# A change to a kernel

A Trainium2 kernel in Tile. Each change is traced through the code before it is run; then its result is given, and at the end why.

## The inputs

From the reference program:

~~~python
D_MODEL = 1024
BATCH = 1
SEQ = 1024
DEPTH = 2
N_EVEN = (DEPTH + 1) // 2
N_ODD = DEPTH // 2
SSD_HEADS = 16
SSD_HEAD_DIM = 64
SSD_INNER = SSD_HEADS * SSD_HEAD_DIM
SSD_GROUPS = 4
SSD_STATE = 128
SSD_CONV = 4
SSD_CONV_PAD = (2, 1)
SSD_CHUNK = 128
SSD_XBC = SSD_INNER + 2 * SSD_GROUPS * SSD_STATE
SC_WIDTH = 1024
SC_CONV = 3
MLA_HEADS = 8
MLA_Q_RANK = 256
MLA_KV_RANK = 128
MLA_NOPE = 64
MLA_ROPE = 32
MLA_V = 64
MLA_WIDTH = MLA_HEADS * MLA_V
ROPE_THETA = 10000.0
ATTN_BLOCK = 128
ATTN_SCALE = (MLA_NOPE + MLA_ROPE) ** -0.5
POOL_WINDOWS = (2, 4, 8, 16)
POOL_GROUP = 128
POOL_WIDTH = POOL_GROUP * len(POOL_WINDOWS)
EPS = 1e-5
ALPHA = (2 * DEPTH) ** 0.25
BETA = (8 * DEPTH) ** -0.25
EVEN_SIZES = (SSD_INNER, SSD_XBC, 2 * SSD_HEADS, SC_WIDTH, SC_WIDTH, SC_WIDTH, SC_WIDTH)
ODD_SIZES = (MLA_Q_RANK, MLA_KV_RANK, MLA_ROPE, MLA_WIDTH, POOL_WIDTH, POOL_WIDTH)
EVEN_PROJ = sum(EVEN_SIZES)
ODD_PROJ = sum(ODD_SIZES)
EVEN_OUT = SSD_INNER + SC_WIDTH
~~~

The reference program's inputs, by name, type and shape:

~~~text
x: float32 [1, 1024, 1024]
positions: int32 [1, 1024]
ev_w_in: float32 [1, 1024, 7200]
ev_conv_w: float32 [1, 4, 2048]
ev_conv_b: float32 [1, 2048]
ev_a_log: float32 [1, 2, 16]
ev_dt_bias: float32 [1, 2, 16]
ev_d_skip: float32 [1, 2, 16]
ev_norm_g: float32 [1, 1024]
ev_sc_conv_w: float32 [1, 3, 1024]
ev_w_out: float32 [1, 2048, 1024]
ev_ln_g: float32 [1, 1024]
ev_ln_b: float32 [1, 1024]
od_w_in: float32 [1, 1024, 1952]
od_q_norm_g: float32 [1, 256]
od_w_uq: float32 [1, 256, 768]
od_kv_norm_g: float32 [1, 128]
od_w_ukv: float32 [1, 128, 1024]
od_pool_w: float32 [1, 4, 128, 128]
od_pool_scale: float32 [1, 512]
od_w_out: float32 [1, 1024, 1024]
od_ln_g: float32 [1, 1024]
od_ln_b: float32 [1, 1024]
~~~

## The kernel

This version passes the check below. Parts that the changes do not touch are left out, as marked.

~~~python
from contextlib import ExitStack
import numpy as np
import concourse.bass as bass
import concourse.tile as tile
from concourse import mybir
from concourse._compat import with_exitstack
F32 = mybir.dt.float32
F32R = mybir.dt.float32r
I32 = mybir.dt.int32
AF = mybir.ActivationFunctionType
ALU = mybir.AluOpType
AX = mybir.AxisListType
PSUM = bass.MemoryType.PSUM
DRAM = bass.MemoryType.DRAM
P = 128
S = 1024
D = 1024
KD = D // P
HALF = 512
NB = S // P
G = 4
# ... lines 22 to 27 left out
NEG = np.float32(-1e30)
def col_range(key):
    kd = key[0]
    if kd == "X":
        return 1024 + 128 * key[1]
    if kd == "B":
        return 2048 + 128 * key[1]
    if kd == "C":
        return 2560 + 128 * key[1]
    if kd == "br":
        return 3104 + 1024 * key[1] + 128 * key[2]
    raise KeyError(key)
def wtile(inputs, key):
    kd = key[0]
    w0 = np.asarray(inputs["ev_w_in"])[0]
    if kd == "Z":
        t = w0[512 * key[2]:512 * key[2] + 512, 256 * key[1]:256 * key[1] + 256]
        return t.reshape(4, P, 256).transpose(1, 0, 2).reshape(P, 1024)
    if kd == "O":
        return np.asarray(inputs["ev_w_out"])[0][128 * key[1]:128 * key[1] + 128]
    if kd == "I":
        t = np.asarray(inputs["od_w_in"])[0][:, key[1]:key[1] + 128]
    else:
        c = col_range(key)
        t = w0[:, c:c + 128]
    return t.reshape(KD, P, P).transpose(1, 0, 2).reshape(P, 1024)
# ... lines 54 to 59 left out
L1_ORDER = "t0 l2 t1 l3 t2 l4 t3 l5 m0 l6 m1 l7".split()
YB_AT = (0, 1, 2, 3, 4, 5, 6, 7)
X_AT = (10, 11, 12, 13)
WOB, WOI, WOG, PI, NV, LA = 2, 3, 1, 1, 0, 2
T4B, T2B, CVB, RAWB, E2B = 1, 6, 3, 3, 4
def main_plan():
    ops = []
    queue = []
    def tile_steps(key):
        return [("fm", key, kk) for kk in range(KD)]
    def to_front(keys):
        n = 0
        while n < len(queue) and queue[n][2] != 0:
            n += 1
        queue[n:n] = [s for key in keys for s in tile_steps(key)]
    def pull(n):
        for _ in range(min(n, len(queue))):
            ops.append(queue.pop(0))
    for key in (("B", 0), ("C", 0), ("X", 0), ("X", 1)):
        queue += tile_steps(key)
    pull(8)
    ops.append(("dt",))
    pull(len(queue))
    for j in range(J0):
        for q in BR_ORDER:
            queue += tile_steps(("br", q, j))
    for g in range(G):
        ops.append(("z0", g))
# ... lines 88 to 94 stand in the diff
            if i > 0:
                ops.append(("p2s", g, C2[i - 1]))
        ops.append(("p2s", g, C2[-1]))
        ops.append(("p2b", g))
        if g + 1 < G:
            to_front([("X", 2 * g + 2), ("X", 2 * g + 3), ("B", g + 1), ("C", g + 1)])
        ops.append(("p3f", g, C3[0]))
        pull(FC)
        for i, c in enumerate(C3):
            if i + 1 < NB:
                ops.append(("p3f", g, C3[i + 1]))
            if g == G - 1 and i == 2:
                ops.append(("tp", 0))
            if g == G - 1 and i == NB - 1:
                ops.append(("tp", 1))
            pull(F3)
            ops.append(("p3b", g, c))
        while any(s[1][0] in ("B", "C", "X") for s in queue):
            pull(1)
    ops.append(("end",))
    ops.append(("tp", 2))
    pull(4)
    ops.append(("tp", 3))
    pull(4)
    ops += [("sw", 0, i) for i in range(SW_N)]
    pull(len(queue))
    ops.append(("sw", 1, 0))
    for n in range(NP):
        for i in range(7):
            ops.append(("sp", n, i))
            if n + 1 < NP and 0 < i + 1 < SW_N:
                ops.append(("sw", n + 1, i + 1))
        if n + 2 < NP:
            ops.append(("sw", n + 2, 0))
        if n in YA_P:
            ops.append(("ya", YA_P.index(n)))
    for c in range(len(YA_P), NB):
        ops.append(("ya", c))
    return ops
SW_N = 6
YA_P = (1, 2)
PAIRS = [p for j in range(J0, 8) for p in ((("br", 1, j), ("br", 2, j)), (("br", 3, j), ("br", 0, j)))]
NP = len(PAIRS)
ODD_ORDER = [c for j in range(4) for c in (928 + 128 * j, 1440 + 128 * j)] + [416 + 128 * j for j in range(4)]
# ... lines 139 to 145 stand in the diff
    seq += [("O", kk) for h in range(2) for kk in range(2 * KD)]
    seq += [("I", c) for c in ODD_ORDER]
# ... lines 148 to 157 stand in the diff
    w = f("ev_w_in")[0]
    w1 = f("od_w_in")[0]
    tiles = [wtile(inputs, key) for key in weight_index()]
    vec = np.zeros((P, V_N), x.dtype)
    cw = f("ev_conv_w")[0]
    vec[:, V_CONVW:V_CONVW + 64] = cw.reshape(4, 16, P).transpose(2, 1, 0).reshape(P, 64)
    vec[:, V_CONVB:V_CONVB + 16] = f("ev_conv_b")[0].reshape(16, P).T
    vec[:, V_SCW:V_SCW + 24] = f("ev_sc_conv_w")[0].reshape(3, 8, P).transpose(2, 1, 0).reshape(P, 24)
    vec[:, V_NG:V_NG + 8] = f("ev_norm_g")[0].reshape(8, P).T
# ... lines 167 to 173 stand in the diff
    consts = np.concatenate([ident, up, up.T, NEG * (1 - up), NEG * (1 - up.T)], axis=1)
    inv = np.zeros((4, 16), np.float32)
    for gi, win in enumerate(POOL_W):
        for e in range(16):
            pos = e if e < 8 else S - 16 + e
            lo, hi = max(pos - win // 2, 0), min(pos + win - win // 2, S)
            inv[gi, e] = np.float32(1.0) / np.float32(hi - lo)
    wukv = f("od_w_ukv")[0].reshape(P, 8, 128)
    return {
        "x": c(x.reshape(NB, P, D)),
        "xT": c(x.reshape(2, HALF, KD, P).transpose(0, 3, 2, 1)),
        "pos": c(f("positions")[0].reshape(NB, P).T),
        "wt": c(np.stack(tiles)),
        "wdt": c(w[:, 3072:3104].reshape(KD, P, 32).transpose(1, 0, 2)),
        "vec": vec,
# ... lines 189 to 194 stand in the diff
        "w1t": c(w1[:, :416].reshape(KD, P, 416).transpose(1, 0, 2)),
        "wuq": c(f("od_w_uq")[0].reshape(2, P, 768).transpose(1, 0, 2)),
        "wuk": c(wukv[:, :, :64].reshape(P, 512)),
        "wuv": c(wukv[:, :, 64:].reshape(P, 512)),
        "pw": c(f("od_pool_w")[0].transpose(1, 0, 2)),
        "wo1": c(f("od_w_out")[0].reshape(KD, P, 1024).transpose(1, 0, 2)),
    }
INV_FREQ = np.array([np.float32(10000.0) ** np.float32(-i / 16.0) for i in range(16)], np.float32)
def fl(ap):
    return ap.rearrange("p a b -> p (a b)")
def bc_last(ap, n):
    s = list(ap.shape)
    return ap.unsqueeze(len(s)).broadcast_to(s + [n])
def bc_mid(ap, axis, n):
    s = list(ap.shape)
    return ap.unsqueeze(axis).broadcast_to(s[:axis] + [n] + s[axis:])
class Weights:
    def __init__(self, k, pool, ahead=1):
        self.k, self.pool, self.ahead = k, pool, ahead
        self.seq, self.idx = weight_seq(), weight_index()
        self.limit = self.seq.index(("O", 0))
        self.loaded = self.done = self.used = 0
        self.raw, self.out = {}, {}
    def load(self, upto):
        while self.loaded < min(upto, self.limit):
            i = self.loaded
            raw = self.pool.tile([P, 1024], F32, name="wraw", tag="wraw", bufs=RAWB)
            self.last = self.k.nc.sync.dma_start(out=raw, in_=self.k.a["wt"][self.idx[self.seq[i]]]).ins
            self.raw[i] = raw
            self.loaded += 1
    def split(self, upto):
        nc = self.k.nc
        while self.done < min(upto, self.limit):
            i = self.done
            self.load(i + 1)
            raw = self.raw.pop(i)
            hi = self.pool.tile([P, 1024], F32R, name="whi", tag="whi", bufs=3)
            lo = self.pool.tile([P, 1024], F32R, name="wlo", tag="wlo", bufs=3)
            nc.scalar.copy(out=hi, in_=raw)
            nc.vector.tensor_tensor(out=lo, in0=raw, in1=hi.bitcast(F32), op=ALU.subtract)
            self.out[i] = (hi, lo)
            self.done += 1
            self.load(i + 2)
    def release(self):
        self.limit = len(self.seq)
        self.split(self.used + 1 + self.ahead)
    def get(self, key):
        i = self.used
        assert self.seq[i] == key, (self.seq[i], key)
        self.split(i + 1 + self.ahead)
        self.used += 1
        return self.out.pop(i)
class K:
    pass
def setup(k):
    nc, tc, ctx, a = k.nc, k.tc, k.ctx, k.a
    k.const = ctx.enter_context(tc.tile_pool(name="const", bufs=1))
    k.big = ctx.enter_context(tc.tile_pool(name="big", bufs=8))
    k.dram = ctx.enter_context(tc.tile_pool(name="dr", bufs=1, space=DRAM))
    cs = k.const.tile([P, 640], F32, name="consts")
    k.ident, k.up, k.lo = (cs[:, 128 * i:128 * i + 128] for i in range(3))
    k.mask = view(cs[:, 384:640], 2)
    k.vec = k.const.tile([P, V_N], F32, name="vec")
    def load_consts():
        nc.sync.dma_start(out=k.vec, in_=a["vec"])
        nc.sync.dma_start(out=cs, in_=a["consts"])
# ... lines 261 to 264 left out
    k.pa = ctx.enter_context(tc.tile_pool(name="psa", bufs=2, space=PSUM))
    k.pb = ctx.enter_context(tc.tile_pool(name="psb", bufs=4, space=PSUM))
def big(k, name):
    return k.big.tile([P, 4096], F32R, name=name, tag="big")
def view(t, n):
    return t.rearrange("p (a b) -> p a b", a=n)
def cody(v, bits):
    out, rest = [], v
    for b in bits:
        m, e = np.frexp(rest)
        q = np.round(m * 2.0 ** b) / 2.0 ** b * 2.0 ** int(e)
        out.append(float(q))
        rest -= q
    out.append(float(np.float32(rest)))
    return out
def rope_tables(k, tmp):
    nc, a = k.nc, k.a
    V = nc.vector
# ... lines 283 to 285 left out
    nc.sync.dma_start(out=posi, in_=a["pos"])
    invf = k.const.tile([P, 16], F32, name="invf")
    nc.sync.dma_start(out=invf, in_=a["invf"].partition_broadcast(P))
    posf = k.const.tile([P, NB], F32, name="posf")
    V.tensor_copy(out=posf, in_=posi)
    rest = t("ang")
    V.tensor_tensor(out=view(rest, NB), in0=bc_last(posf, 16), in1=bc_mid(invf, 1, NB), op=ALU.mult)
# ... lines 293 to 297 left out
        V.tensor_scalar(out=nn, in0=v, scalar1=float(1.0 / two_pi), scalar2=mag, op0=ALU.mult, op1=ALU.add)
        V.tensor_scalar(out=nn, in0=nn, scalar1=mag, scalar2=None, op0=ALU.subtract)
    nn = t("rnn")
    for i, sh in enumerate((18, 6, None)):
        if sh is not None:
# ... lines 303 to 308 left out
            for cc in cody(c - two_pi if c > np.pi else c, (9, 10)):
                q = t("rq")
                V.tensor_scalar(out=q, in0=top, scalar1=2.0 ** -sh, scalar2=cc, op0=ALU.mult, op1=ALU.mult)
                terms.append(q)
# ... lines 313 to 316 left out
        V.scalar_tensor_tensor(out=ph, in0=nn, scalar=-P1, in1=ph, op0=ALU.mult, op1=ALU.add)
# ... lines 318 to 329 left out
        V.scalar_tensor_tensor(out=acc, in0=nn, scalar=-pc, in1=acc, op0=ALU.mult, op1=ALU.add)
    lim = 3.1415925
    V.tensor_scalar(out=acc, in0=acc, scalar1=lim, scalar2=-lim, op0=ALU.min, op1=ALU.max)
    V.scalar_tensor_tensor(out=nn, in0=acc, scalar=-1.0, in1=acc, op0=ALU.mult, op1=ALU.max)
    V.tensor_scalar(out=nn, in0=nn, scalar1=-1.0, scalar2=float(np.float32(np.pi / 2)), op0=ALU.mult, op1=ALU.add)
    nc.scalar.activation(out=k.sin2[:, :, 16:32], in_=view(acc, NB), func=AF.Sin)
    nc.scalar.activation(out=k.cos2[:, :, 0:16], in_=view(nn, NB), func=AF.Sin)
    V.tensor_copy(out=k.cos2[:, :, 16:32], in_=k.cos2[:, :, 0:16])
    V.tensor_scalar(out=k.sin2[:, :, 0:16], in0=k.sin2[:, :, 16:32], scalar1=-1.0, scalar2=None, op0=ALU.mult)
def mm3(nc, out, shi, slo, mhi, mlo, start, stop):
    nc.tensor.matmul(out, shi, mhi, start=start, stop=False)
    nc.tensor.matmul(out, shi, mlo, start=False, stop=False)
    nc.tensor.matmul(out, slo, mhi, start=False, stop=stop)
def mm6(nc, outs, shi, slo, mhis, mlos, start, stop):
    for out, mhi, mlo in zip(outs, mhis, mlos):
        nc.tensor.matmul(out, shi, mhi, start=start, stop=False)
        nc.tensor.matmul(out, shi, mlo, start=False, stop=False)
    for out, mhi in zip(outs, mhis):
# ... lines 348 to 359 stand in the diff
    nc.sync.dma_start(out=alog, in_=a["alog"].partition_broadcast(P))
    dsk = tp.tile([P, 32], F32, name="dsk")
    nc.sync.dma_start(out=dsk, in_=a["dsk"].partition_broadcast(P))
    k.dsum = sp.tile([P, 16], F32, name="dsum")
# ... lines 364 to 377 stand in the diff
    V.reciprocal(out=s, in_=s)
    V.tensor_tensor(out=s, in0=s, in1=e, op=ALU.mult)
    V.tensor_tensor(out=s2, in0=s, in1=s, op=ALU.mult)
    V.tensor_scalar(out=p, in0=s2, scalar1=1.0 / 17.0, scalar2=None, op0=ALU.mult)
    for j in range(7, 0, -1):
        V.scalar_tensor_tensor(out=p, in0=p, scalar=1.0 / (2 * j + 1), in1=s2, op0=ALU.add, op1=ALU.mult)
    V.scalar_tensor_tensor(out=p, in0=p, scalar=1.0, in1=s, op0=ALU.add, op1=ALU.mult)
    V.tensor_scalar(out=X, in0=X, scalar1=0.0, scalar2=None, op0=ALU.max)
    dt = t("dt")
    V.scalar_tensor_tensor(out=dt, in0=p, scalar=2.0, in1=X, op0=ALU.mult, op1=ALU.add)
    da = t("da")
    V.scalar_tensor_tensor(out=view(da, NB), in0=view(dt, NB), scalar=-1.0, in1=bc_mid(aexp, 1, NB), op0=ALU.mult, op1=ALU.mult)
    ones = tp.tile([P, P], F32, name="ones")
    nc.vector.memset(ones, 1.0)
    cp = k.pb.tile([P, 512], F32, name="cps", tag="pb")
# ... lines 393 to 402 left out
    nc.scalar.copy(out=k.cs, in_=cp[:, 0:256])
# ... lines 404 to 406 left out
    V.tensor_tensor(out=dec, in0=cp[:, 256:512], in1=k.cs, op=ALU.subtract)
    nc.scalar.activation(out=dec, in_=dec, func=AF.Exp)
    V.tensor_scalar(out=dt, in0=dt, scalar1=0.25, scalar2=None, op0=ALU.mult)
    V.tensor_tensor(out=k.dw, in0=dec, in1=dt, op=ALU.mult)
    V.tensor_scalar(out=dt, in0=dt, scalar1=1e-37, scalar2=None, op0=ALU.max)
    nc.scalar.activation(out=dt, in_=dt, func=AF.Ln)
    V.tensor_tensor(out=k.eb, in0=dt, in1=k.cs, op=ALU.subtract)
    k.crow = k.dram.tile([NB, 2, 16 * P], F32, name="crow")
    rowT = big(k, "rowT").bitcast(F32)[:32, 0:NB * P].rearrange("p (c l) -> p c l", c=NB)
    for q in range(2):
        rp = k.pb.tile([P, 512], F32, name="rps", tag="pb")
        for c in range(4):
            nc.tensor.transpose(out=rp[:32, P * c:P * c + P], in_=k.cs[:, 32 * (4 * q + c):32 * (4 * q + c) + 32], identity=k.ident)
        nc.scalar.copy(out=fl(rowT[:, 4 * q:4 * q + 4]), in_=rp[:32])
    nc.sync.dma_start(out=k.crow.rearrange("c d (h l) -> (d h) c l", l=P), in_=rowT)
def split(nc, hi, lo, src, lo_eng, scale=None):
    if scale is None:
        nc.scalar.copy(out=hi, in_=src)
        lo_eng.tensor_tensor(out=lo, in0=src, in1=hi.bitcast(F32), op=ALU.subtract)
    else:
        nc.scalar.mul(out=hi, in_=src, mul=scale)
        nc.vector.scalar_tensor_tensor(out=lo, in0=src, scalar=scale, in1=hi.bitcast(F32), op0=ALU.mult, op1=ALU.subtract)
def layer0_main(k):
    nc, tc, a = k.nc, k.tc, k.a
    V, A, GP, PE = nc.vector, nc.scalar, nc.gpsimd, nc.tensor
    W = k.W
    k.x1d = k.dram.tile([NB, P, D], F32, name="x1d")
    k.yad = k.dram.tile([NB, P, D], F32, name="yad")
    k.ybd = k.dram.tile([NB, P, S], F32, name="ybd")
    bctx, sctx = ExitStack(), ExitStack()
    cvp = bctx.enter_context(tc.tile_pool(name="cvp", bufs=1))
    k.dts_pool = sctx.enter_context(tc.tile_pool(name="dts", bufs=1))
    dctx = ExitStack()
    dtp = dctx.enter_context(tc.tile_pool(name="dtt", bufs=1))
    wdt = dtp.tile([P, 256], F32, name="dtraw")
    nc.sync.dma_start(out=wdt, in_=a["wdt"].rearrange("p k f -> p (k f)"))
    xs = [[big(k, f"x{h}{q}").rearrange("p (s a t) -> p s a t", s=2, a=4) for q in range(2)] for h in range(2)]
# ... lines 444 to 480 stand in the diff
    def t4(name):
        return cvp.tile([P, S], F32, name=name, tag="t4", bufs=T4B)
    def t2(name, dt=F32):
        return tp.tile([P, 512], dt, name=name, tag="t2", bufs=T2B)
    def cv(name):
        return cvp.tile([P, 512], F32, name=name, tag="cv", bufs=CVB)
    def t1(name, dt=F32):
        return tp.tile([P, 256], dt, name=name, tag="t1", bufs=4)
    groups = [dict() for _ in range(G)]
    def conv_half(ps, idx, dst, h):
        w = lambda j: k.vec[:, V_CONVW + 4 * idx + j:V_CONVW + 4 * idx + j + 1]
        lo = HALF * h
        acc = cv("cacc")
        A.activation(out=acc, in_=ps[:, lo:lo + HALF], func=AF.Identity, bias=k.vec[:, V_CONVB + idx:V_CONVB + idx + 1], scale=w(2))
        for j, sh in ((1, -1), (0, -2), (3, 1)):
            a0 = -sh if h == 0 and sh < 0 else 0
            a1 = HALF - sh if h == 1 and sh > 0 else HALF
            V.scalar_tensor_tensor(out=acc[:, a0:a1], in0=ps[:, lo + a0 + sh:lo + a1 + sh], scalar=w(j), in1=acc[:, a0:a1], op0=ALU.mult, op1=ALU.add)
        th = cv("cth")
        A.activation(out=th, in_=acc, func=AF.Tanh, scale=0.5)
        if dst is None:
            dst = acc
        V.scalar_tensor_tensor(out=dst, in0=th, scalar=1.0, in1=acc, op0=ALU.add, op1=ALU.mult)
        return dst
    br = {}
    def br_conv(u, j):
        hs = [slice(0, HALF), slice(HALF, S)]
        w = lambda i: k.vec[:, V_SCW + 3 * j + i:V_SCW + 3 * j + i + 1]
        br["a"] = []
        for h in range(2):
            acc = cvp.tile([P, 512], F32, name="bra", tag="bra", bufs=2)
            A.mul(out=acc, in_=u[:, hs[h]], mul=w(1))
            for i, sh in ((0, -1), (2, 1)):
                a0 = 1 if h == 0 and sh < 0 else 0
                a1 = HALF - 1 if h == 1 and sh > 0 else HALF
                lo = HALF * h + sh
                V.scalar_tensor_tensor(out=acc[:, a0:a1], in0=u[:, lo + a0:lo + a1], scalar=w(i), in1=acc[:, a0:a1], op0=ALU.mult, op1=ALU.add)
            br["a"].append(acc)
    def fm_finish(key, ps):
        kd = key[0]
        if kd == "X":
            g, j = key[1] // 2, key[1] % 2
            st = groups[g]
            if j == 0 and "xfm" not in st:
                st["xfm"] = view(big(k, "xfm").bitcast(F32), 4)
            for h in range(2):
                conv_half(ps, key[1], st["xfm"][:, j, HALF * h:HALF * h + HALF], h)
        elif kd in ("B", "C"):
            g, q = key[1], "BC".index(kd)
            st = groups[g]
            if "xfm" not in st:
                st["xfm"] = view(big(k, "xfm").bitcast(F32), 4)
            for h in range(2):
                conv_half(ps, 8 + 4 * q + g, st["xfm"][:, 2 + q, HALF * h:HALF * h + HALF], h)
        else:
            q, j = key[1], key[2]
            hs = [slice(0, HALF), slice(HALF, S)]
            if q == 1:
                br["u"] = t4("bru")
                A.copy(out=br["u"], in_=ps)
# ... lines 541 to 547 left out
            else:
                for h in range(2):
                    th = cv("brt")
                    A.activation(out=th, in_=ps[:, hs[h]], func=AF.Tanh, scale=0.5)
                    V.scalar_tensor_tensor(out=th, in0=th, scalar=1.0, in1=ps[:, hs[h]], op0=ALU.add, op1=ALU.mult)
                    acc = br["a"][h]
                    GP.tensor_tensor(out=acc, in0=acc, in1=th, op=ALU.mult)
                    nc.sync.dma_start(out=k.ybd[j, :, hs[h]], in_=acc)
    live = {}
    def op_fm(key, kk):
        if kk == 0:
            live[key] = (W.get(key), k.pa.tile([P, 1024], F32, name="gps", tag="pa"))
        (whi, wlo), ps = live[key]
        wh, wl = view(whi, KD), view(wlo, KD)
        mm6(nc, halves(ps), wh[:, kk, :], wl[:, kk, :], *zip(*(xhl(h, kk) for h in range(2))), kk == 0, kk == KD - 1)
        if kk == KD - 1:
            del live[key]
# ... lines 565 to 573 stand in the diff
    def op_z(g, c):
        st = groups[g]
        h, o = c // 4, (c % 4) * P
        ps = k.pb.tile([P, 512], F32, name="zps", tag="pb")[:, 0:256]
        for kk in range(KD):
            wh, wl = st["zw"][kk // 4]
            mm3(nc, ps, *(t[:, o:o + P] for t in xhl(h, kk)), view(wh, 4)[:, kk % 4, :], view(wl, 4)[:, kk % 4, :], kk == 0, kk == KD - 1)
        zt = t1("zt")
        A.activation(out=zt, in_=ps, func=AF.Tanh, scale=0.5)
        V.scalar_tensor_tensor(out=st["zs"][:, c, :], in0=zt, scalar=1.0, in1=ps, op0=ALU.add, op1=ALU.mult)
    def s_cols(c):
        return slice(256 if c == NB - 1 else 0, 256 if c == 0 else 512)
    def h_cols(c):
        return slice(256 if c == 0 else 0, 256 if c == NB - 1 else 512)
    def dirs(cols):
        return slice(cols.start // 256, cols.stop // 256)
    def op_p2(g, c):
        st = groups[g]
        g4 = slice(4 * g, 4 * g + 4)
        hin = st["hin"]
        ps = k.pb.tile([P, 512], F32, name="xps", tag="pb")
        for j in range(3):
            PE.transpose(out=ps[:, P * j:P * j + P], in_=st["xfm"][:, j, P * c:P * c + P], identity=k.ident)
        A.copy(out=st["xtm"][:, c, :], in_=ps[:, 0:256])
        bhl = t1("bhl", F32R)
        bh, bl = bhl[:, 0:P], bhl[:, P:256]
        split(nc, bh, bl, ps[:, 256:384], V)
# ... lines 601 to 604 left out
        V.tensor_tensor(out=xd.rearrange("p (q h d) -> p q h d", q=2, h=HPG)[:, d], in0=bc_mid(xv, 1, d.stop - d.start), in1=bc_last(dw4[:, c, d, g4], HD), op=ALU.mult)
        xh, xl = t2("xdh", F32R), t2("xdl", F32R)
        split(nc, xh[:, cols], xl[:, cols], xd[:, cols], nc.gpsimd)
        st["s", c] = (bh, bl, xh[:, cols], xl[:, cols])
    def op_p2s(g, c):
        st = groups[g]
        g4 = slice(4 * g, 4 * g + 4)
        hin = st["hin"]
        bh, bl, xh, xl = st.pop(("s", c))
        sps = k.pb.tile([P, 512], F32, name="sps", tag="pb")
        mm3(nc, sps[:, s_cols(c)], bh, bl, xh, xl, True, True)
        for d in range(2):
# ... lines 617 to 623 left out
            elif c == (0, NB - 1)[d]:
                A.copy(out=dst, in_=src)
                st["seen", d].add(c)
            else:
                A.copy(out=dst, in_=src)
                st["late", d].append(c)
    def h_decay(g, c, d):
        o = 256 * d
        hm = t1("hm")
        GP.tensor_tensor(out=view(hm, HPG), in0=view(groups[g]["hin"][:, c, o:o + 256], HPG), in1=bc_last(et4[:, c, d, 4 * g:4 * g + 4], HD), op=ALU.mult)
        return hm
    def op_p2b(g):
        st = groups[g]
# ... lines 637 to 644 left out
    def op_p3f(g, c):
        st = groups[g]
        g4 = slice(4 * g, 4 * g + 4)
        blk = slice(P * c, P * c + P)
        cbp = k.pb.tile([P, 512], F32, name="cbp", tag="pb")[:, 0:P]
        PE.matmul(cbp, st["xfm"][:, 2, blk], st["xfm"][:, 3, blk], start=True, stop=True)
        E2 = tp.tile([P, 2, 512], F32, name="E2", tag="E2", bufs=E2B)
        E, tb = E2[:, 0], E2[:, 1]
        hs = slice(512 * g, 512 * g + 512)
        nc.sync.dma_start(out=E2, in_=k.crow[c:c + 1, :, hs].partition_broadcast(P))
        E4 = E2.rearrange("p d (h l) -> p d h l", h=HPG)
        V.tensor_tensor(out=E4, in0=E4, in1=bc_mid(k.mask, 2, HPG), op=ALU.add)
        for h in range(HPG):
            for d in range(2):
                A.activation(out=E4[:, d, h], in_=E4[:, d, h], func=AF.Exp, bias=eb4[:, c, d, 4 * g + h:4 * g + h + 1])
        V.tensor_tensor(out=E, in0=E, in1=tb, op=ALU.add)
        V.tensor_tensor(out=view(E, HPG), in0=view(E, HPG), in1=bc_mid(cbp, 1, HPG), op=ALU.mult)
        st["f", c] = E
    def op_p3b(g, c):
        st = groups[g]
        M = st.pop(("f", c))
        g4 = slice(4 * g, 4 * g + 4)
        blk = slice(P * c, P * c + P)
        xt = st["xtm"][:, c, :]
        yo = k.pb.tile([P, 512], F32, name="yo", tag="pb")
        cols = h_cols(c)
        d = dirs(cols)
        PE.matmul(yo[:, cols], st["xfm"][:, 3, blk], st["hin"][:, c, cols], start=True, stop=True)
        to = t2("to")
        tov, yov = (t.rearrange("p (d h e) -> p d h e", d=2, h=HPG)[:, d] for t in (to, yo))
        V.tensor_tensor(out=tov, in0=yov, in1=bc_last(ecs4[:, c, d, g4], HD), op=ALU.mult)
        yd = k.pb.tile([P, 512], F32, name="yd", tag="pb")[:, 0:256]
        for h in range(HPG):
            PE.matmul(yd[:, HD * h:HD * h + HD], M[:, P * h:P * h + P], xt[:, HD * h:HD * h + HD], start=True, stop=True)
# ... lines 679 to 682 left out
        V.tensor_tensor(out=ta, in0=yd, in1=ta, op=ALU.add)
        yg = t1("yg")
        GP.tensor_tensor(out=yg, in0=ta, in1=st["zs"][:, c, :], op=ALU.mult)
        A.activation(out=ta, in_=yg, func=AF.Square, accum_out=k.ssq[:, c, g:g + 1])
        nc.sync.dma_start(out=k.yad[c, :, 256 * g:256 * g + 256], in_=yg)
    def op_end():
        r = k.const.tile([P, NB], F32, name="rinv")
        V.tensor_reduce(out=r, in_=k.ssq, axis=AX.X, op=ALU.add)
        V.tensor_scalar(out=r, in0=r, scalar1=1.0 / (16 * 1024), scalar2=EPS, op0=ALU.mult, op1=ALU.add)
        GP.tensor_tensor(out=r, in0=r, in1=k.neghalf.broadcast_to([P, NB]), op=ALU.pow)
        V.tensor_scalar(out=r, in0=r, scalar1=0.25, scalar2=None, op0=ALU.mult)
# ... lines 694 to 696 left out
    T = {}
    def op_tp(kk):
        ra, rb = (W.pool.tile([P, 1024], F32, name="xtraw", tag="wraw", bufs=RAWB) for _ in range(2))
        for r, q in ((ra, kk), (rb, kk + 4)):
            nc.sync.dma_start(out=view(r, 2), in_=a["xT"][:, :, q, :].rearrange("h p t -> p h t"))
        a0, a1, b0, b1 = ra[:, 0:HALF], ra[:, HALF:S], rb[:, 0:HALF], rb[:, HALF:S]
        for o, p, q in ((a0, a1, a0), (a1, b1, a1), (b1, b1, a0), (b0, b0, b1)):
            V.tensor_tensor(out=o, in0=p, in1=q, op=ALU.subtract)
        t = big(k, "xT4").rearrange("p (s a t) -> p s a t", s=2, a=4)
        for i, r in ((0, ra), (2, rb)):
            split(nc, t[:, 0, i:i + 2, :], t[:, 1, i:i + 2, :], view(r, 2), V)
        T[kk] = t
    sp = [dict() for _ in PAIRS]
    def op_sw(n, i):
        st = sp[n]
        if i == 0:
            st["r"] = []
            for key in PAIRS[n]:
                r = W.pool.tile([P, 1024], F32, name="sraw", tag="wraw", bufs=RAWB)
                nc.sync.dma_start(out=r, in_=a["wt"][W.idx[key]])
# ... lines 717 to 742 left out
        A.copy(out=t, in_=ps)
        return t
    def comb(out, ps, t):
        V.tensor_tensor(out=out, in0=ps, in1=t, op=ALU.add)
    def silu2(h, src):
        th = cv("brt")
        A.activation(out=th, in_=src, func=AF.Tanh, scale=0.5)
        V.scalar_tensor_tensor(out=th, in0=th, scalar=1.0, in1=src, op0=ALU.add, op1=ALU.mult)
# ... lines 751 to 758 left out
        st = sp[n]
# ... lines 760 to 765 left out
        ps = st[bank]
        wh, wl = (view(t, 4) for t in st.pop(left))
        for kk in range(4):
# ... lines 769 to 820 left out
        A.mul(out=y, in_=y, mul=k.rinv[:, c:c + 1])
        ps = k.pa.tile([P, 1024], F32, name="yat", tag="pa")
        for f in range(KD):
            PE.transpose(out=ps[:, P * f:P * f + P], in_=y[:, P * f:P * f + P], identity=k.ident)
        V.tensor_tensor(out=view(y, KD), in0=view(ps, KD), in1=bc_last(k.vec[:, V_NG:V_NG + KD], P), op=ALU.mult)
# ... lines 826 to 830 left out
def row_add(k, xr, ps):
    for n in range(2):
        sl = slice(HALF * n, HALF * n + HALF)
        k.nc.vector.scalar_tensor_tensor(out=xr[:, sl], in0=xr[:, sl], scalar=ALPHA, in1=ps[n], op0=ALU.mult, op1=ALU.add)
def row_stats(k, pool, xr, ps=None):
    nc = k.nc
    V = nc.vector
    st6 = pool.tile([P, 2, 6], F32, name="st6", tag="st6", bufs=2)
    for n in range(2):
        sl = slice(HALF * n, HALF * n + HALF)
        if ps is not None:
            V.scalar_tensor_tensor(out=xr[:, sl], in0=xr[:, sl], scalar=ALPHA, in1=ps[n], op0=ALU.mult, op1=ALU.add)
        V.bn_stats(out=st6[:, n, :], in_=xr[:, sl])
    mv = pool.tile([P, 2], F32, name="mv", tag="mv", bufs=2)
    V.bn_aggr(out=mv, in_=st6)
    rs = pool.tile([P, 1], F32, name="rs", tag="rs", bufs=2)
    V.tensor_scalar(out=rs, in0=mv[:, 1:2], scalar1=EPS, scalar2=None, op0=ALU.add)
    nc.gpsimd.tensor_tensor(out=rs, in0=rs, in1=k.neghalf, op=ALU.pow)
    return mv[:, 0:1], rs
def outproj0(k):
    nc, tc, a = k.nc, k.tc, k.a
    V, A, GP, PE = nc.vector, nc.scalar, nc.gpsimd, nc.tensor
    W = k.W
# ... lines 854 to 858 left out
    by = {}
# ... lines 860 to 865 left out
    def yb_load(j):
        raw = W.pool.tile([P, D], F32, name="ybr", tag="wraw", bufs=RAWB)
# ... lines 868 to 877 left out
        V.tensor_scalar(out=nm, in0=mean, scalar1=-1.0, scalar2=None, op0=ALU.mult)
        A.activation(out=xr, in_=xr, func=AF.Identity, bias=nm)
        A.mul(out=xr, in_=xr, mul=rs)
# ... lines 881 to 888 left out
        ps = k.pa.tile([P, 1024], F32, name="lnt2", tag="pa")
# ... lines 890 to 893 left out
    for h in range(2):
        ps = []
        for c in range(4):
            if c < 2:
                t = k.pa.tile([P, 1024], F32, name="ops", tag="pa")
                ps.append([t[:, 0:HALF], t[:, HALF:D]])
            else:
                ps.append([k.pb.tile([P, 512], F32, name="ops", tag="pb") for _ in range(2)])
        def gemm(kk, c, w):
            mm6(nc, ps[c], *yhl(kk, 4 * h + c), halves(w[0]), halves(w[1]), kk == 0, kk == 2 * KD - 1)
        for kk in range(2 * KD - 2):
# ... lines 905 to 929 left out
def layer1_in(k):
    nc, tc, a = k.nc, k.tc, k.a
    V, A, GP, PE = nc.vector, nc.scalar, nc.gpsimd, nc.tensor
    W = k.W
# ... lines 934 to 936 left out
    for q in range(4):
        raw = W.pool.tile([P, 1024], F32, name="w1raw", tag="wraw", bufs=RAWB)
# ... lines 939 to 942 left out
    st = {}
# ... lines 944 to 948 left out
        ps = k.pb.tile([P, 512], F32, name="tps", tag="pb")
        for kk in range(KD):
            mm3(nc, ps[:, 0:416], k.x1hi[h][:, kk, o:o + P], k.x1lo[h][:, kk, o:o + P], w1h[:, kk, :], w1l[:, kk, :], kk == 0, kk == KD - 1)
        ss = pool.tile([P, 2], F32, name="ss2", tag="ss2", bufs=2)
        A.activation(out=k.qkt[:, c, 0:256], in_=ps[:, 0:256], func=AF.Square, accum_out=ss[:, 0:1])
        A.activation(out=k.qkt[:, c, 256:384], in_=ps[:, 256:384], func=AF.Square, accum_out=ss[:, 1:2])
        V.tensor_scalar(out=ss[:, 0:1], in0=ss[:, 0:1], scalar1=1.0 / 256, scalar2=EPS, op0=ALU.mult, op1=ALU.add)
        V.tensor_scalar(out=ss[:, 1:2], in0=ss[:, 1:2], scalar1=1.0 / 128, scalar2=EPS, op0=ALU.mult, op1=ALU.add)
        GP.tensor_tensor(out=ss, in0=ss, in1=k.neghalf.broadcast_to([P, 2]), op=ALU.pow)
        V.tensor_scalar(out=k.qkt[:, c, 0:256], in0=ps[:, 0:256], scalar1=ss[:, 0:1], scalar2=None, op0=ALU.mult)
        V.tensor_scalar(out=k.qkt[:, c, 256:384], in0=ps[:, 256:384], scalar1=ss[:, 1:2], scalar2=None, op0=ALU.mult)
        m1 = pool.tile([P, 2, 32], F32, name="m1", tag="m1", bufs=2)
        V.tensor_tensor(out=m1[:, 0, :], in0=ps[:, 384:416], in1=k.cos2[:, c, :], op=ALU.mult)
        V.tensor_tensor(out=m1[:, 1, 0:16], in0=ps[:, 400:416], in1=k.sin2[:, c, 0:16], op=ALU.mult)
        V.tensor_tensor(out=m1[:, 1, 16:32], in0=ps[:, 384:400], in1=k.sin2[:, c, 16:32], op=ALU.mult)
        V.tensor_tensor(out=k.krt[:, c, :], in0=m1[:, 0, :], in1=m1[:, 1, :], op=ALU.add)
    return tok
def layer1_fm(k, tok, ln_t, close0):
    nc, tc, a = k.nc, k.tc, k.a
    V, A, GP, PE = nc.vector, nc.scalar, nc.gpsimd, nc.tensor
    W = k.W
    wts, parts_ps = {}, {}
    tiles = [("I", c) for c in ODD_ORDER]
# ... lines 972 to 974 left out
        whi, wlo = wts[i]
        wh, wl = view(whi, KD), view(wlo, KD)
        ps = k.pb.tile([P, 512], F32, name="fps", tag="pb")
        for kk in range(KD):
# ... lines 979 to 990 left out
    invc = pool.tile([P, 4, 16], F32, name="invc")
# ... lines 992 to 999 left out
    k.zs = view(big(k, "zsc").bitcast(F32), 4)
# ... lines 1001 to 1003 left out
    def evac(i, h):
        ps = parts_ps.pop((i, h))
        sl = slice(HALF * h, HALF * h + HALF)
# ... lines 1007 to 1021 left out
        A.activation(out=dst, in_=ps, func=AF.Tanh, scale=0.5)
        V.scalar_tensor_tensor(out=dst, in0=dst, scalar=1.0, in1=ps, op0=ALU.add, op1=ALU.mult)
# ... lines 1024 to 1039 left out
        V.scalar_tensor_tensor(out=pf, in0=cur[:, 8:8 + S], scalar=1.0 / POOL_W[gi], in1=u[:, 8:8 + S], op0=ALU.mult, op1=ALU.subtract)
# ... lines 1041 to 1047 left out
    def pool_mm(gi):
        ph, pl = pool_in.pop(gi)
        for h in range(2):
            sl = slice(HALF * h, HALF * h + HALF)
# ... lines 1052 to 1072 left out
def layer1_wu(k):
    nc, tc, a = k.nc, k.tc, k.a
    GP = nc.gpsimd
# ... lines 1076 to 1082 left out
    for q in range(2):
        raw = k.W.pool.tile([P, 1024], F32, name="uqraw", tag="wraw", bufs=RAWB)
        nc.sync.dma_start(out=raw[:, 0:768], in_=a["wuq"][:, q, :])
        split(nc, uqh[:, q, :], uql[:, q, :], raw[:, 0:768], GP)
    raw = k.W.pool.tile([P, 1024], F32, name="ukraw", tag="wraw", bufs=RAWB)
# ... lines 1088 to 1093 left out
def layer1_up(k, pool, wu, krope, knope):
    nc = k.nc
    V, A, PE = nc.vector, nc.scalar, nc.tensor
# ... lines 1097 to 1103 left out
        ps = k.pb.tile([P, 512], F32, name="cqt", tag="pb")
# ... lines 1105 to 1116 left out
        ps = k.pa.tile([P, 1024], F32, name="qps", tag="pa")
# ... lines 1118 to 1122 left out
        A.copy(out=dst[:, :, :, 0:64], in_=qv[:, :, :, 0:64])
# ... lines 1124 to 1126 left out
        V.tensor_tensor(out=m1, in0=qv[:, :, :, 64:96], in1=cb, op=ALU.mult)
# ... lines 1128 to 1130 left out
        V.tensor_tensor(out=dst[:, :, :, 64:96], in0=m1, in1=m2, op=ALU.add)
# ... lines 1132 to 1150 left out
def attention(k):
    nc, tc, a = k.nc, k.tc, k.a
    V, A, GP, PE = nc.vector, nc.scalar, nc.gpsimd, nc.tensor
# ... lines 1154 to 1159 left out
    V.tensor_copy(out=krp[:, :, 64:96], in_=k.krt)
    def krope(h):
        ps = k.pb.tile([P, 512], F32, name="krps", tag="pb")
        for c in range(4):
            PE.transpose(out=ps[:96, P * c:P * c + P], in_=krp[:, 4 * h + c, :], identity=k.ident)
        sl = slice(HALF * h, HALF * h + HALF)
# ... lines 1166 to 1168 left out
    def prep(hd):
        qT = pool.tile([96, 2, S], F32R, name="qT", tag="qT", bufs=2)
        for h in range(2):
            sl = slice(HALF * h, HALF * h + HALF)
# ... lines 1173 to 1177 left out
    def knope(hd):
        for h in range(2):
            sl = slice(HALF * h, HALF * h + HALF)
# ... lines 1181 to 1186 left out
    def scores(hd, i):
        qT, kt = qTs[hd], kT[hd % 3]
        ps = k.pa.tile([P, 1024], F32, name="sps", tag="pa")
        blk = slice(P * i, P * i + P)
        for h in range(2):
            sl = slice(HALF * h, HALF * h + HALF)
            mm3(nc, ps[:, sl], qT[:, 0, blk], qT[:, 1, blk], kt[:, 0, sl], kt[:, 1, sl], True, True)
        nm = pool.tile([P, 1], F32, name="nm", tag="nm", bufs=3)
        V.tensor_reduce(out=nm, in_=ps, axis=AX.X, op=ALU.max)
        V.tensor_scalar(out=nm, in0=nm, scalar1=-ATT_SCALE, scalar2=None, op0=ALU.mult)
        pt = pool.tile([P, S], F32, name="pt", tag="pt", bufs=3)
        sm = pool.tile([P, 1], F32, name="sm", tag="sm", bufs=3)
        A.activation(out=pt, in_=ps, func=AF.Exp, bias=nm, scale=ATT_SCALE, accum_out=sm)
# ... lines 1200 to 1203 left out
    def trans(hd, i, pt):
# ... lines 1205 to 1209 left out
        for h in range(2):
            ps = k.pb.tile([P, 512], F32, name="tps2", tag="pb")
            for c in range(4):
                PE.transpose(out=ps[:, P * c:P * c + P], in_=pt[:, P * (4 * h + c):P * (4 * h + c) + P], identity=k.ident)
            pv = view(ps, 4)
            split(nc, PT[:, 0, 4 * h:4 * h + 4, o:o + P], PT[:, 1, 4 * h:4 * h + 4, o:o + P], pv, V)
    def pv(hd, q, part):
        PT = PTs[hd, q]
        h = q // 2
        if q % 2 == 0 and part == 0:
            Ys[hd, h] = k.pb.tile([P, 512], F32, name="yps", tag="pb")
        y = Ys[hd, h]
        o = (q % 2) * 256
        for c in range(4 * part, 4 * part + 4):
            vt = k.vv[c // 4][:, c % 4, hd, :]
            if c > 0:
                PE.matmul(y[0:64, o:o + 256], vt[:, 0:64], PT[:, 1, c, :], start=False, stop=False)
            PE.matmul(y[:, o:o + 256], vt, PT[:, 0, c, :], start=c == 0, stop=c == NB - 1)
            if c == 0:
                PE.matmul(y[0:64, o:o + 256], vt[:, 0:64], PT[:, 1, c, :], start=False, stop=False)
        if part == 1:
            po = 64 * (hd % 2)
            t = pool.tile([P, 512], F32, name="yt", tag="yt", bufs=2)[po:po + 64]
            A.copy(out=t[:, 0:256], in_=y[64:128, o:o + 256])
            A.copy(out=t[:, 256:512], in_=y[0:64, o:o + 256])
            GP.tensor_tensor(out=t[:, 0:256], in0=t[:, 256:512], in1=t[:, 0:256], op=ALU.add)
            z = k.zs[po:po + 64, hd // 2, 256 * q:256 * q + 256]
# ... lines 1237 to 1243 left out
    for n, (hd, i) in enumerate(work):
# ... lines 1245 to 1252 left out
        if op1 is not None and len(op1.next) + len(op1.raws) > 4 and n % WOI == 0:
            op1.split()
# ... lines 1255 to 1263 left out
        if pvq:
            pv(*pvq.pop(0))
# ... lines 1266 to 1268 left out
    while pvq:
        pv(*pvq.pop(0))
# ... lines 1271 to 1274 left out
class OutProj1:
# ... lines 1276 to 1283 left out
    def load(self):
        k = self.k
        sq = self.next.pop(0)
        raw = self.pool.tile([P, D], F32, name="woraw", tag="woraw", bufs=WOB)
        k.nc.sync.dma_start(out=raw, in_=k.a["wo1"][:, 4 * sq[0] + sq[1], :])
        self.raws.append((sq, raw))
    def split(self):
        k = self.k
        (s, q), raw = self.raws.pop(0)
        if s not in self.wo:
            self.wo[s] = [view(big(k, f"wo{s}{x}"), 4) for x in "hl"]
        h, l = self.wo[s]
        split(k.nc, h[:, q, :], l[:, q, :], raw, k.nc.gpsimd if s == 1 and q % 2 < WOG else k.nc.vector)
    def part(self, c, s):
        k, nc = self.k, self.k.nc
        blk = slice(P * c, P * c + P)
        y = self.pool.tile([P, 2, 4, P], F32R, name="yhl", tag="yhl", bufs=2)
        src = k.yd if s == 1 else k.zs
        split(nc, y[:, 0], y[:, 1], src[:, :, blk], nc.vector, scale=0.5)
        if s == 1:
            if c % 4 < 2:
                ps = k.pa.tile([P, 1024], F32, name="o1ps", tag="pa")
                self.ps[c] = [ps[:, 0:HALF], ps[:, HALF:D]]
            else:
                self.ps[c] = [k.pb.tile([P, 512], F32, name="o1ps", tag="pb") for _ in range(2)]
# ... lines 1309 to 1314 left out
    def run(self, out):
        k, nc, tc, a = self.k, self.k.nc, self.k.tc, self.k.a
        V, GP = nc.vector, nc.gpsimd
        with tc.tile_pool(name="op1", bufs=1) as pool:
            lng = pool.tile([P, D], F32, name="lng1")
            lnb = pool.tile([P, D], F32, name="lnb1")
            nc.sync.dma_start(out=lng, in_=a["ln"][2:3, :].partition_broadcast(P))
            nc.sync.dma_start(out=lnb, in_=a["ln"][3:4, :].partition_broadcast(P))
            while self.raws or self.next:
                if self.raws:
                    self.split()
                if self.next:
                    self.load()
            for c in range(NB):
                blk = slice(P * c, P * c + P)
# ... lines 1330 to 1335 left out
                hs = [slice(0, HALF), slice(HALF, D)]
# ... lines 1337 to 1342 left out
                    nc.sync.dma_start(out=out[blk, hs[n]], in_=xn[:, hs[n]])
def build(ctx, tc, a, out):
    k = K()
    k.nc, k.tc, k.ctx, k.a = tc.nc, tc, ctx, a
    setup(k)
    k.wctx = ExitStack()
    k.W = Weights(k, k.wctx.enter_context(tc.tile_pool(name="w0", bufs=2)))
    layer0_main(k)
    outproj0(k)
    attention(k).run(out)
    return k
@with_exitstack
# ... lines 1355 to 1361 stand in the diff
    arrays = pack(inputs)
    nc = _bacc.Bacc("TRN2", target_bir_lowering=False, num_devices=1, dynamic_dma_scratch_size=1024)
    feeds, args = {}, []
    for name in NAMES:
        arr = np.ascontiguousarray(arrays[name])
        feeds[f"in_{name}_dram"] = arr
        args.append(nc.dram_tensor(f"in_{name}_dram", arr.shape, mybir.dt.from_np(arr.dtype), kind="ExternalInput").ap())
    args.append(nc.dram_tensor("out_0_dram", (S, D), F32, kind="ExternalOutput").ap())
    with tile.TileContext(nc, schedule_with_timeline_sim=True) as tc:
        kernel_body(tc, *args)
    r = _run(nc, [feeds], core_ids=[0])
    return r.results[0]["out_0_dram"].reshape(1, S, D)
~~~

## The check

Each version is built for the chip and then run in the instruction-level simulator with its race detector on. The run must end, and the outputs must be finite and agree with the reference within bounds. A version can fail by a data race, a semaphore race, a deadlock, NaN or inf, wrong values, a read of memory that it has not written, or a refusal by the build. The simulator fills memory that was never written with NaN and refuses most reads of bytes that still belong to an earlier tile. Tile gives a tile its slot at its first write; tiles of one tag take their slots in the order in which the code first writes them, while other ready work may be reordered; a deadlock over slots is found when the kernel is built. The race detector takes semaphore waits and drains, with what follows from them, as order. Queue order serves between TensorE's matmuls and transposes, except in the row-tile case below; on another engine it does not order a compute instruction's write after an earlier compute instruction's read, whatever the distance. It also counts as data races, when nothing orders them, two engines on one PSUM bank and 32-partition quadrant, reads included; two matmuls from different row tiles of one tiling mode into one bank and quadrant; and two Pool instructions in which different Q7 cores both read or both write the same 16 partitions, the cores being counted from each operand's start partition. A wait on an engine's compute instruction covers its earlier compute instructions. Most reads of SBUF or PSUM bytes last written under another tensor's name are refused, padding included.

## Change 1, to the kernel above

~~~diff
--- before.py
+++ after.py
@@ -88,7 +88,8 @@
         pull(FB)
         for i, c in enumerate(C2):
             ops.append(("p2", g, c))
-            ops.append(("z", g, c))
+            if g > 0:
+                ops.append(("z", g, c))
             pull(F2)
             if (g, i) == ROPE_AT:
                 ops.append(("rope",))
@@ -139,7 +140,7 @@
 def weight_seq():
     seq = []
     for op in main_plan():
-        if op[0] == "z0":
+        if op[0] == "z0" and op[1] > 0:
             seq += [("Z", op[1], 0), ("Z", op[1], 1)]
         elif op[0] == "fm" and op[2] == 0:
             seq.append(op[1])
@@ -148,10 +149,10 @@
     return seq
 def weight_index():
     idx = {}
-    for key in weight_seq() + [key for p in PAIRS for key in p]:
+    for key in weight_seq() + [("Z", 0, 0), ("Z", 0, 1)] + [key for p in PAIRS for key in p]:
         idx.setdefault(key, len(idx))
     return idx
-V_CONVW, V_CONVB, V_SCW, V_NG, V_QG, V_KVG, V_PS, V_DTB, V_N = 0, 64, 80, 104, 112, 114, 115, 119, 120
+V_CONVW, V_CONVB, V_SCW, V_NG, V_QG, V_KVG, V_PS, V_N = 0, 64, 80, 104, 112, 114, 115, 119
 def pack(inputs):
     f = lambda n: np.asarray(inputs[n])
     x = f("x")[0]
@@ -167,7 +168,6 @@
     vec[:, V_QG:V_QG + 2] = f("od_q_norm_g")[0].reshape(2, P).T
     vec[:, V_KVG:V_KVG + 1] = f("od_kv_norm_g")[0].reshape(1, P).T
     vec[:, V_PS:V_PS + 4] = f("od_pool_scale")[0].reshape(4, P).T
-    vec[:32, V_DTB] = f("ev_dt_bias")[0].reshape(32)
     c = np.ascontiguousarray
     ident = np.eye(P, dtype=np.float32)
     up = np.triu(np.ones((P, P), np.float32))
@@ -189,6 +189,7 @@
         "consts": consts,
         "alog": c(f("ev_a_log")[0].reshape(1, 32)),
         "dsk": c(f("ev_d_skip")[0].reshape(1, 32)),
+        "dtb": c(f("ev_dt_bias")[0].reshape(1, 32)),
         "ln": c(np.stack([f("ev_ln_g")[0], f("ev_ln_b")[0], f("od_ln_g")[0], f("od_ln_b")[0]])),
         "invf": INV_FREQ.reshape(1, 16),
         "invc": inv.reshape(1, 64),
@@ -348,12 +349,7 @@
         nc.tensor.matmul(out, slo, mhi, start=False, stop=stop)
 def halves(t):
     return [t[:, 0:HALF], t[:, HALF:2 * HALF]]
-def dt_path(k, tp, ps):
-    nc = k.nc
-    dtT = tp.tile([64, 1024], F32, name="dtT")
-    nc.scalar.activation(out=dtT, in_=ps[:64], func=AF.Identity, bias=k.vec[:64, V_DTB:V_DTB + 1])
-    return lambda: dt_chain(k, tp, dtT)
-def dt_chain(k, tp, dtT):
+def dt_chain(k, tp, X):
     nc, a, sp = k.nc, k.a, k.dts_pool
     V = nc.vector
     alog = tp.tile([P, 32], F32, name="alog")
@@ -364,14 +360,8 @@
     V.tensor_tensor(out=k.dsum, in0=dsk[:, 0:16], in1=dsk[:, 16:32], op=ALU.add)
     aexp = tp.tile([P, 32], F32, name="aexp")
     nc.scalar.activation(out=aexp, in_=alog, func=AF.Exp)
-    pt = k.pb.tile([P, 512], F32, name="dps", tag="pb")
-    for c in range(NB):
-        nc.tensor.transpose(out=pt[:, 64 * c:64 * c + 64], in_=dtT[:, P * c:P * c + P], identity=k.ident[:64, :64])
     t = lambda nm: tp.tile([P, 256], F32, name=nm)
-    X, e, s, s2, p = t("dx"), t("de"), t("dsv"), t("ds2"), t("dp")
-    pv = view(pt, NB)
-    nc.scalar.copy(out=view(X, NB), in_=pv[:, :, 0:32])
-    V.tensor_tensor(out=view(X, NB), in0=pv[:, :, 32:64], in1=view(X, NB), op=ALU.add)
+    e, s, s2, p = t("de"), t("dsv"), t("ds2"), t("dp")
     V.scalar_tensor_tensor(out=e, in0=X, scalar=-1.0, in1=X, op0=ALU.mult, op1=ALU.max)
     nc.scalar.activation(out=e, in_=e, func=AF.Exp, scale=-1.0)
     V.tensor_scalar(out=s, in0=e, scalar1=2.0, scalar2=None, op0=ALU.add)
@@ -444,37 +434,62 @@
     def xhl(h, kk):
         t = xs[h][kk // 4]
         return t[:, 0, kk % 4, :], t[:, 1, kk % 4, :]
-    whl = dtp.tile([P, KD, 64], F32R, name="dthl")
-    split(nc, whl[:, :, 0:32], whl[:, :, 32:64], view(wdt, KD), V)
-    ps = k.pa.tile([P, 1024], F32, name="dtg", tag="pa")
+    zdh, zdl = (dtp.tile([P, KD, 288], F32R, name=f"zd{x}") for x in "hl")
+    zps = []
+    for c in range(NB):
+        if c < 4:
+            if c % 2 == 0:
+                zp = k.pa.tile([P, 1024], F32, name="zdp", tag="pa")
+            zps.append(zp[:, HALF * (c % 2):HALF * (c % 2) + 288])
+        else:
+            zps.append(k.pb.tile([P, 512], F32, name="zdp", tag="pb")[:, 0:288])
+        if c % 2 == 1 and c < 4:
+            zps.append(view(zp, 2)[:, :, 0:288])
+    zpair, zps = [zps[2], zps[5]], zps[0:2] + zps[3:5] + zps[6:]
     for kk in range(KD):
+        if kk % 4 == 0:
+            zr = view(dtp.tile([P, 1024], F32, name="zraw", tag="zraw", bufs=1), 4)
+            zsrc = a["wt"][W.idx["Z", 0, kk // 4]].rearrange("p (k f) -> p k f", k=4)
+            nc.sync.dma_start(out=zr[:, 0:1], in_=zsrc[:, 0:1])
         raw = view(W.pool.tile([P, 1024], F32, name="xraw", tag="wraw", bufs=RAWB), 2)
         if kk == 0:
-            for h in range(2):
-                nc.sync.dma_start(out=raw[:, h, :], in_=a["xT"][h, :, kk, :])
+            nc.sync.dma_start(out=raw[:, 0, :], in_=a["xT"][0, :, kk, :])
+            nc.sync.dma_start(out=wdt, in_=a["wdt"].rearrange("p k f -> p (k f)"))
+            nc.sync.dma_start(out=raw[:, 1, :], in_=a["xT"][1, :, kk, :])
         else:
             nc.sync.dma_start(out=raw, in_=a["xT"][:, :, kk, :].rearrange("h p t -> p h t"))
+        if kk % 4 == 0:
+            nc.sync.dma_start(out=zr[:, 1:4], in_=zsrc[:, 1:4])
+        split(nc, zdh[:, kk, 0:256], zdl[:, kk, 0:256], zr[:, kk % 4], V)
         for h in range(2):
             split(nc, *xhl(h, kk), raw[:, h, :], V)
+            if kk + h == 0:
+                split(nc, zdh[:, :, 256:288], zdl[:, :, 256:288], view(wdt, KD), V)
         if kk == 1:
             k.load_consts()
         if kk == 5:
             W.load(1)
-        for h in range(2):
-            sl = slice(HALF * h, HALF * h + HALF)
-            if kk > 0:
-                PE.matmul(ps[:32, sl], whl[:, kk, 0:32], xhl(h, kk)[1], start=False, stop=False)
-            PE.matmul(ps[:64, sl], whl[:, kk, :], xhl(h, kk)[0], start=kk == 0, stop=kk == KD - 1)
-            if kk == 0:
-                PE.matmul(ps[:32, sl], whl[:, kk, 0:32], xhl(h, kk)[1], start=False, stop=False)
+        for c in range(NB):
+            o = (c % 4) * P
+            mm3(nc, zps[c], *(t[:, o:o + P] for t in xhl(c // 4, kk)), zdh[:, kk, :], zdl[:, kk, :], kk == 0, kk == KD - 1)
     W.split(1)
-    dt_finish = dt_path(k, dtp, ps)
     k.cos2 = k.const.tile([P, NB, 32], F32, name="cos2")
     k.sin2 = k.const.tile([P, NB, 32], F32, name="sin2")
     tp = eb4 = dw4 = ecs4 = et4 = None
     def op_dt():
         nonlocal tp, eb4, dw4, ecs4, et4
-        dt_finish()
+        st = groups[0]
+        zx = big(k, "zx").bitcast(F32)
+        st["zs"], st["xtm"] = view(zx[:, 0:2048], NB), view(zx[:, 2048:4096], NB)
+        X = dtp.tile([P, 256], F32, name="dx")
+        dtb = dtp.tile([P, 32], F32, name="dtb")
+        nc.sync.dma_start(out=dtb, in_=a["dtb"].partition_broadcast(P))
+        for c, n, p in [(0, 2, zpair[0]), (2, 2, zpair[1])] + [(c, 1, zps[c].unsqueeze(1)) for c in range(4, NB)]:
+            V.tensor_tensor(out=view(X, NB)[:, c:c + n], in0=p[:, :, 256:288], in1=bc_mid(dtb, 1, n), op=ALU.add)
+            zt = view(cv("zt")[:, 0:256 * n], n)
+            A.activation(out=zt, in_=p[:, :, 0:256], func=AF.Tanh, scale=0.5)
+            V.scalar_tensor_tensor(out=st["zs"][:, c:c + n], in0=zt, scalar=1.0, in1=p[:, :, 0:256], op0=ALU.add, op1=ALU.mult)
+        dt_chain(k, dtp, X)
         dctx.close()
         tp = sctx.enter_context(tc.tile_pool(name="ssdt", bufs=1))
         eb4, dw4, ecs4, et4 = (t.rearrange("p (c d h) -> p c d h", c=NB, d=2) for t in (k.eb, k.dw, k.ecs, k.etot))
@@ -565,9 +580,10 @@
             fm_finish(key, ps)
     def op_z0(g):
         st = groups[g]
-        st["zw"] = (W.get(("Z", g, 0)), W.get(("Z", g, 1)))
-        zx = big(k, "zx").bitcast(F32)
-        st["zs"], st["xtm"] = view(zx[:, 0:2048], NB), view(zx[:, 2048:4096], NB)
+        if g > 0:
+            st["zw"] = (W.get(("Z", g, 0)), W.get(("Z", g, 1)))
+            zx = big(k, "zx").bitcast(F32)
+            st["zs"], st["xtm"] = view(zx[:, 0:2048], NB), view(zx[:, 2048:4096], NB)
         st["hin"] = view(big(k, "hin").bitcast(F32), NB)
         for d in range(2):
             st["seen", d], st["late", d] = set(), []
@@ -1355,7 +1371,7 @@
 def kernel_body(ctx, tc, *args):
     *ins, out = args
     build(ctx, tc, dict(zip(NAMES, ins)), out)
-NAMES = ["x", "xT", "pos", "wt", "wdt", "vec", "consts", "alog", "dsk", "ln", "invf", "invc", "w1t", "wuq", "wuk", "wuv", "pw", "wo1"]
+NAMES = ["x", "xT", "pos", "wt", "wdt", "vec", "consts", "alog", "dsk", "dtb", "ln", "invf", "invc", "w1t", "wuq", "wuk", "wuv", "pw", "wo1"]
 def kernel(**inputs):
     import concourse.bacc as _bacc
     from concourse.bass_utils import run_bass_kernel_spmd as _run
~~~

### Trace

Step 1. The hunks, in order.
- `main_plan`: op `z` is dropped for g = 0. `pull(8)` before `("dt",)` stays.
- `weight_seq`: no Z keys for g = 0.
- `weight_index`: `("Z",0,0)` and `("Z",0,1)` are appended. `V_DTB` goes and V_N becomes 119.
- `pack`: the bias leaves `vec` and enters as `dtb`, [1, 32].
- `dt_path` goes, and `dt_chain` takes X. One pb tile (`dps`) and eight transposes go.
- `layer0_main` prologue: `dthl` and `dtg` go. `zdh`, `zdl` [P, 8, 288], `zraw`, two pa tiles and four pb tiles `zdp` come in.
- `op_dt`: evacuates `zps` through `cv("zt")`, writes X and `zs`, and creates `zx`.
- `op_z0`: W.get and `zx` only for g > 0.
- `NAMES`: gains `dtb`.

Step 2. Weight order. `Weights.get` asserts `self.seq[i] == key`. For g = 0 `op_z0` no longer calls get, and seq lacks the two Z keys. For g = 1..3 both keep them. `W.idx["Z", 0, kk // 4]` needs an index, which the appended keys give, and `pack` stacks `weight_index()` in the same order. Consistent.

Step 3. List arithmetic in the prologue. c = 0 and 1 append entries 0 and 1, then the pair view is entry 2. c = 2 and 3 append entries 3 and 4, with the pair at 5. c = 4..7 are entries 6..9. `zpair = [zps[2], zps[5]]` takes both pairs, and `zps[0:2] + zps[3:5] + zps[6:]` leaves eight, indexed by c. Correct.

Step 4. PSUM geometry. A pa tile is 1024 fp32, which is 4 KiB or two banks; two slots make four banks. A pb tile is one bank, and four slots make four more. All eight banks now hold `zdp`. Each c has 288 columns starting at a bank start (offset 0 or 512), so no group crosses a bank. `start=kk == 0` falls only on the first matmul of `mm3`, one group per bank, so no group's start clears another's bits; the Trainium skill's PSUM page gives the bank and quadrant as the cleared region.

Step 5. Values and operands. For kk = 0, `zr[:, 0:1]` is loaded before the first split and `zr[:, 1:4]` is loaded before kk = 1 reads it. At kk = 4 a new `zraw` reuses the one slot after kk = 3's readers. Columns 256:288 of `zdh` and `zdl` are written for all kk at kk + h = 0, before the matmuls. The stationary is xT and the moving operand is w, giving token rows by 256 z columns plus 32 dt columns. The Z source is [P, 4, 256], with kk % 4 selecting rows 128·kk, and columns 0:256 are group 0. `p[:, :, 256:288]` is PSUM and `dtb` is SBUF, so DVE has one PSUM input. The x 0.5 on z stays in the tanh, as in `op_z`. `dtb` is filled by its DMA before the read. These numbers hold.

Step 6. Space. In dtp the printed tiles are wdt 1024, zd 2 x 9216, zraw 4096, dx 1024, four small tiles 512, e/s/s2/p 4096, dt and da 2048, ones 512: 31744 bytes, with some lines unseen. The ssdt pool that takes the same place afterwards holds at least t2 12288, t1 4096 and E2 16384, which is 32768. The known part of the peak therefore does not rise above a later one. The full total cannot be formed because const and dts lines are left out.

Step 7. Who gets PSUM next? The plan begins with key `("B", 0)`, and `pull(8)` emits `fm B0` for kk = 0..7 before `("dt",)`. At kk = 0 `op_fm` makes `k.pa.tile([P, 1024], F32, name="gps", tag="pa")`, the third tile of a two-slot tag. Its first write is mm6 at kk = 0. Before the change the prologue held only one pa tile, `dtg`, so `gps` had the other. Now it needs the first `zdp` pair's slot. That slot comes free only after the pair's last readers, which are in `op_dt`: the add into X, the tanh into `zt`, and the `scalar_tensor_tensor` into `st["zs"]`.
Is that alone fatal? Those readers are on DVE and ACT, the matmul is on TensorE, and other ready work may be moved ahead. So they might run first if nothing ties them to B0.

Step 8. Does anything tie them? The tanh writes `cv("zt")`: pool cvp, tag `cv`, CVB = 3. At kk = 7 of B0, `op_fm` reaches `fm_finish(key, ps)`, whose branch for "B" calls `conv_half` for h = 0 and 1. Each call makes `acc = cv("cacc")` and `th = cv("cth")`, in the same tag. In code order the first writes of tag `cv` are cacc0, cth0, cacc1, cth1 and then the `zt` of pair 0. Tiles of one tag are first written in code order, so `zt` cannot be written before cacc0.
cacc0's first write is `A.activation(out=acc, in_=ps[:, lo:lo + HALF], ...)` with ps = `gps`. It needs all eight kk of B0's matmuls.
The circle is: gps matmul -> slot of zdp pair 0 -> tanh into zt -> cacc0 written before zt -> gps matmul. No instruction in it can go first. More cv slots would not help, since the tie is the order of first writes.

Step 9. A second tie, independent of `cv`. `zs` lives in `zx = big(k, "zx")`, tag `big`. B0's `fm_finish` makes `xfm` in the same tag, first written by the last instruction of `conv_half`. In code order `xfm` is written before `zx`. The read of `p[:, :, 0:256]` that writes `zs` is another last reader of pair 0, so it too waits for B0's convolution. Same circle through another tag; `big` has eight slots (xs uses four), so lack of slots plays no part.

Step 10. Could `gps` take the other pa slot? That holds pair 1 (c = 2, 3), whose readers are later in the same `op_dt` loop and write `zt` and `zs` too. Both pa slots stay shut. The dispatcher lines are left out, but `main_plan` itself places `pull(8)` before `("dt",)`.

Step 11. The remaining places. `dt_chain`'s `cps` takes a pb slot after `op_dt` has emitted the reads of c = 4..7, so code order there is sound. `op_z0(0)` uses `groups[0]["zs"]` and `["xtm"]` set in `op_dt`, ahead of the first `z0`. `op_p2` does not need `zw`. No further fault shows in the printed lines.

Step 12. Weighing. The arithmetic, indices and operands hold. The slot circle of steps 7 to 9 stands on every schedule and is met while the kernel is built, before any simulated instruction. The forecast is a deadlock over the pa slots, with the `cv` and `big` first-write orders closing the circle.

Verdict before the run: it deadlocks (chance of passing: 4 in 100).

### Result

The version deadlocked.

~~~text
DeadlockException: Deadlock detected!
Tile whi_625 (needed by I-627, InstTensorCopy from kernel.py::234) is waiting for a slot of tag 'whi' (without tag= or offset=, a tile's tag is its name) of pool 'w0' (bufs=3); all of that tag's slots are held by whi_373, whi_381, whi_554.
Tile wraw_772 (needed by I-773, InstDMACopy from kernel.py::223) is waiting for a slot of tag 'wraw' (without tag= or offset=, a tile's tag is its name) of pool 'w0' (bufs=3); all of that tag's slots are held by wraw_558, wraw_629, wraw_700.
Tile gps_387 (needed by I-388, InstMatmult from kernel.py::346) is waiting for a slot of tag 'pa' of pool 'psa' (bufs=2); all of that tag's slots are held by zdp_97, zdp_98.
Tile cps_515 (needed by I-516, InstMatmult from kernel.py::385) is waiting for a slot of tag 'pb' of pool 'psb' (bufs=4); all of that tag's slots are held by zdp_100, zdp_101, zdp_102, zdp_99.
If the tiles on a line above must be live at the same time, raise bufs= for their tag or give some of them another tag.
  line 1386, in kernel: with tile.TileContext(nc, schedule_with_timeline_sim=True) as tc:
~~~

## Trying a fix

Step 7 found it: `gps_387` waits on `pa`, held by `zdp_97` and `zdp_98`; `cps_515` likewise waits on `pb`, held by `zdp_99` to `zdp_102`. The repair must put the `op_dt` evacuations before B0 in code order, so `("dt",)` goes ahead of the first pull.

~~~diff
--- before.py
+++ after.py
@@ -78,5 +78,4 @@
     for key in (("B", 0), ("C", 0), ("X", 0), ("X", 1)):
         queue += tile_steps(key)
-    pull(8)
     ops.append(("dt",))
     pull(len(queue))
~~~

With `dt` first, every `zt` precedes `cacc` and `zx` precedes `xfm`, so all `zdp` slots open before `cps` and `gps` ask for them. The weight order is unchanged. Tag `big` then holds four x tiles, `zx`, `rowT`, `xfm` and `hin`, at most eight. The new risk is small; what remains is a fault hidden behind the build, such as a race in the new prologue. Chance of passing: 87 in 100.

The patched version passed the check.

The run confirms that reading all `zdp` tiles out before `gps` is asked for ends the deadlock; the patched version was not run on a chip. The patch cures the fault for the check. It gives up the placing of B0's eight steps ahead of `dt_chain`. The "must" above is too strict: tags of their own for `zt` and `zx` would also take away both first-write ties; no run tested that or the SBUF space it needs. `op_dt` could instead be split, with the readout before `pull(8)` and `dt_chain` after it; no run tested that.

## Why change 1 failed

The first half of the rule comes from the check: tiles of one tag are first written in code order; the other half is that a slot frees only after its tile's last use, which for the `zdp` tiles is a read. A readout that frees a slot therefore may not stand, in code order, behind work that needs that slot and shares an output tag with the readout. The earlier kernel had the same `pull(8)`, but its prologue held one `pa` tile, `dtg`, and B0's accumulator took the other slot.

On a chip. The build stops while the instructions are being ordered, so no program exists and nothing reaches a chip.

The trace in hindsight. The forecast of a deadlock was right. Steps 7 and 8 decided it, and both hold; step 9 adds a second link through `big`. One side remark in step 11 is false: `op_z0(0)` does not use `zs` or `xtm`, since for g = 0 it only makes `hin` and the `seen` and `late` entries; later operations such as `op_p2` and `op_p3b` use them. The verdict does not rest on it. The result settles the hold on `pa` and shows that `pb` was stuck as well. Step 11 called the code order of `cps` sound and did not follow this: the reads of c = 4..7 also write `zt` and `zs`, so they wait as well. The dispatcher and the full space sum rest on left-out lines; the pass of the patched version, with the same tiles, shows that the space fits.

To carry over. When a prologue comes to hold every slot of a tag, check whether an operation placed before its readout asks for that tag. Check too whether that operation's results share any tag with the readout's outputs, since the first-write order of that tag closes the circle.
